# A change to a kernel

A Trainium2 kernel in Tile for eight cores. Each change is traced through the code before it is run; then its result is given, and at the end why.

## The inputs

From the reference program:

~~~python
D_MODEL = 2048
BATCH = 1
SEQ = 256
DEPTH = 1
CHUNK = 64
D_BRANCH = D_MODEL // 2
HEAD_DIM = 64
RWKV_HEADS = D_BRANCH // HEAD_DIM
ATTN_HEADS = D_BRANCH // HEAD_DIM
LORA_DECAY = 64
LORA_ICLR = 64
DECAY_SCALE = 0.606531
PAST_CHUNKS = 8
PAST = PAST_CHUNKS * CHUNK
BAND = (PAST_CHUNKS + 1) * CHUNK
REL_CLIP = 256
N_BRANCH = 2
NORM_EPS = 1e-6
GN_EPS = 64e-5
IN_SIZES = (D_BRANCH,) * 8 + (D_MODEL,) * 2
D_IN = sum(IN_SIZES)
kernel_name = "hybrid_rwkv7_chunkattn_gated_block"
_first_inputs = setup_float32
_narrow_inputs = setup_float32
~~~

## The kernel

This version passes the check below. Lines that stand in the diff are not repeated here, as marked.

~~~python
from concourse import mybir
import concourse.bass as bass
BF = mybir.dt.bfloat16
F = mybir.dt.float32
A = mybir.AluOpType
AF = mybir.ActivationFunctionType
X = mybir.AxisListType.X
GROUPS = [list(range(8))]
DECAY = 0.606531
def input_shard_spec():
    a = ("core_a", "core_b", "hbm")
    return {
        "mu_rkv": (None, None, a),
        "w0": (None, a), "a0": (None, a), "k_k": (None, a), "k_a": (None, a),
        "ln_x_g": (None, a), "ln_x_b": (None, a),
        "w2": (None, None, a), "a2": (None, None, a),
        "r_k": (None, a, None), "rel_bias": (None, a, None),
        "w_branch_rwkv": (None, None, a), "w_branch_attn": (None, None, a),
        "b_merge": (None, None, a), "w_out": (None, None, a),
        "post_norm_g": (None, a),
    }
def kernel(tc, ins, outs):
    with tc.sbuf_pool(name="sb", bufs=1) as sb, tc.psum_pool(name="ps", bufs=1) as pp:
        _body(tc, ins, outs, sb, pp)
def _body(tc, ins, outs, sb, pp):
# ... lines 26 to 132 stand in the diff
    MU = lambda i: vec[:, i:i + 1]
    KK, KA, LG, LB = vec[:, 5:6], vec[:, 6:7], vec[:, 7:8], vec[:, 8:9]
    vec2 = T([128, 10], F, "vec2")
    V.tensor_scalar(vec2[:, 0:3], vec[:, 0:3], -1.0, 1.0, A.mult, A.add)
    V.tensor_scalar(vec2[:, 3:5], vec[:, 3:5], 0.5, None, A.mult)
    V.tensor_scalar(vec2[:, 5:6], KA, 0.5, None, A.mult)
    V.tensor_scalar(vec2[:, 6:7], KA, -0.5, 1.0, A.mult, A.add)
    bmh = T([128, 4], F, "bmh")
# ... lines 141 to 349 stand in the diff
            mm(ps[:, 0:128], MT[c][:], St[c][:], start=False)
# ... lines 351 to 366 stand in the diff
            n = 128 * (j + 1)
            bt_ = T([128, n], BF, f"bias{h}{j}")
            hi = 255 + 128 * j
            P.tensor_copy(bt_[:], bw[:, h, hi - n + 1:hi + 1][:, ::-1])
# ... lines 371 to 394 stand in the diff
            V.tensor_reduce(mx[:], sp[:, 0:n], X, A.max, negate=True)
            pr = T([128, n], BF, f"pr{h}{j}")
            rsum = T([128, 1], F, f"rsum{h}{j}")
            S.activation(pr[:], sp[:, 0:n], AF.Exp, bias=mx[:], accum_out=rsum[:])
# ... lines 399 to 505 stand in the diff
~~~

## The check

Each version is built for the chip and then run in the instruction-level simulator with its race detector on. The run must end, and the outputs must be finite and agree with the reference within bounds. A version can fail by a data race, a semaphore race, a deadlock, NaN or inf, wrong values, a read of memory that it has not written, or a refusal by the build. The simulator fills memory that was never written with NaN and refuses most reads of bytes that still belong to an earlier tile. Tile gives a tile its slot at its first write; tiles of one tag take their slots in the order in which the code first writes them, while other ready work may be reordered; a deadlock over slots is found when the kernel is built. The race detector takes semaphore waits and drains, with what follows from them, as order. Queue order serves between TensorE's matmuls and transposes, except in the row-tile case below; on another engine it does not order a compute instruction's write after an earlier compute instruction's read, whatever the distance. It also counts as data races, when nothing orders them, two engines on one PSUM bank and 32-partition quadrant, reads included; two matmuls from different row tiles of one tiling mode into one bank and quadrant; and two Pool instructions in which different Q7 cores both read or both write the same 16 partitions, the cores being counted from each operand's start partition. A wait on an engine's compute instruction covers its earlier compute instructions. Most reads of SBUF or PSUM bytes last written under another tensor's name are refused, padding included.

## Change 1, to the kernel above

~~~diff
--- before.py
+++ after.py
@@ -26,107 +26,157 @@
     nc = tc.nc
     V, S, P, PE = nc.vector, nc.scalar, nc.gpsimd, nc.tensor
     out = outs[0]
-    TAGS = {"junk": "big", "res": "big", "hT": "hT", "evo": "hT", "w_r": "wr", "evr": "wr", "w_k": "wk", "eva": "wk",
-            "w_mr": "wmr", "evm": "wmr"}
+    TAGS = {"w_r": "wr", "evr0": "wr", "w_k": "wk", "eva": "wk", "w_v": "wv", "evr1": "wv",
+            "w_mr": "wmr", "evm0": "wmr", "w_ma": "wma", "evm1": "wma", "w_qa": "wqa", "evo0": "wqa", "w_ka": "wka", "evo1": "wka",
+            "junk": "junk", "res0": "junk"}
     def T(shape, dt, name):
         return sb.tile(shape, dt, name=name, tag=TAGS.get(name, name))
-    def PS(tag, dt=F, bufs=2):
-        return pp.tile([128, 512 if dt == F else 1024], dt, name=tag, tag=tag, bufs=bufs)
+    BUFS = {"c": 4, "pj": 2, "at": 2}
+    def PS(tag, dt=F):
+        return pp.tile([128, 512 if dt == F else 1024], dt, name=tag, tag=tag, bufs=BUFS[tag])
     def mm(o, l, r, start=True, stop=True, **k):
         PE.matmul(o, l, r, start=start, stop=stop, **k)
     pid = nc.sync.partition_id()
-    pida = nc.scalar.partition_id()
     x = T([128, 2, 2048], BF, "x")
     xv = ins["x"][0].rearrange("(t p) d -> p t d", p=128)
     nc.sync.dma_start(out=x[:, 0], in_=xv[:, 0])
-    nc.scalar.dma_start(out=x[:, 1], in_=xv[:, 1])
+    nc.sync.dma_start(out=x[:, 1], in_=xv[:, 1])
     g16 = T([128, 16], BF, "g16")
-    nc.sync.dma_start(out=g16[:], in_=ins["pre_norm_g"][0].rearrange("(p k) -> p k", p=128))
+    nc.scalar.dma_start(out=g16[:], in_=ins["pre_norm_g"][0].rearrange("(p k) -> p k", p=128))
     muwa = T([128, 2, 16], BF, "muwa")
-    nc.sync.dma_start(out=muwa[:], in_=ins["mu_wa"][0].rearrange("b (p k) -> p b k", p=128))
+    nc.scalar.dma_start(out=muwa[:], in_=ins["mu_wa"][0].rearrange("b (p k) -> p b k", p=128))
+    w1a1 = T([128, 2, 16, 64], BF, "w1a1")
+    nc.sync.dma_start(out=w1a1[:, 0], in_=ins["w1"][0].rearrange("(p k) c -> p k c", p=128))
+    nc.sync.dma_start(out=w1a1[:, 1], in_=ins["a1"][0].rearrange("(p k) c -> p k c", p=128))
     rows = T([32, 128], BF, "rows")
     nc.sync.dma_start(out=rows[0:3, :], in_=ins["mu_rkv"][0])
     for i, n in enumerate(["w0", "a0", "k_k", "k_a", "ln_x_g", "ln_x_b"]):
-        (nc.sync if i % 2 else nc.scalar).dma_start(out=rows[3 + i:4 + i, :], in_=ins[n][:, :])
+        nc.sync.dma_start(out=rows[3 + i:4 + i, :], in_=ins[n][:, :])
     nc.sync.dma_start(out=rows[9:10, :], in_=ins["r_k"].rearrange("o h n -> o (h n)"))
-    nc.scalar.dma_start(out=rows[10:14, :], in_=ins["b_merge"][0].rearrange("b (t p) -> (b t) p", p=128))
-    w1a1 = T([128, 16, 2, 64], BF, "w1a1")
-    nc.sync.dma_start(out=w1a1[:, :, 0, :], in_=ins["w1"][0].rearrange("(p k) c -> p k c", p=128))
-    nc.scalar.dma_start(out=w1a1[:, :, 1, :], in_=ins["a1"][0].rearrange("(p k) c -> p k c", p=128))
+    nc.sync.dma_start(out=rows[10:14, :], in_=ins["b_merge"][0].rearrange("b (t p) -> (b t) p", p=128))
+    wv = ins["w_in"][0].rearrange("(p k) c -> p k c", p=128)
+    wg = {}
+    def load_w(name, j):
+        wg[name] = T([128, 16, 128], BF, "w_" + name)
+        nc.sync.dma_start(out=wg[name][:], in_=wv[:, :, bass.ds(pid * 128 + j * 1024, 128)])
+    load_w("k", 1)
     w2a2 = T([128, 128], BF, "w2a2")
     nc.sync.dma_start(out=w2a2[0:64, :], in_=ins["w2"][0])
-    nc.scalar.dma_start(out=w2a2[64:128, :], in_=ins["a2"][0])
-    wv = ins["w_in"][0].rearrange("(p k) c -> p k c", p=128)
-    wg = {}
-    def load_w(name, j, eng, p):
-        wg[name] = T([128, 16, 128], BF, "w_" + name)
-        eng.dma_start(out=wg[name][:], in_=wv[:, :, bass.ds(p * 128 + j * 1024, 128)])
-    load_w("r", 0, nc.sync, pid)
-    load_w("k", 1, nc.scalar, pida)
-    load_w("v", 2, nc.sync, pid)
-    load_w("qa", 4, nc.scalar, pida)
-    load_w("ka", 5, nc.sync, pid)
-    load_w("va", 6, nc.scalar, pida)
+    nc.sync.dma_start(out=w2a2[64:128, :], in_=ins["a2"][0])
+    load_w("v", 2)
+    load_w("r", 0)
+    load_w("qa", 4)
+    load_w("ka", 5)
     bw = T([128, 2, 384], BF, "bw")
     rb = ins["rel_bias"]
     for h in range(2):
         rbv = rb[0, h:h + 1, 1:2]
         nc.sync.dma_start(out=bw[:, h, :], in_=bass.AP(rbv.tensor, rbv.offset, [[1, 128], [1, 384]]))
-    load_w("za", 7, nc.sync, pid)
-    load_w("zr", 3, nc.scalar, pida)
-    for n, j, e, p in (("mr", 0, nc.sync, pid), ("ma", 1, nc.scalar, pida)):
+    load_w("va", 6)
+    load_w("zr", 3)
+    load_w("za", 7)
+    wb = {}
+    def load_m(n, j):
         wg[n] = T([128, 16, 256], BF, "w_" + n)
-        e.dma_start(out=wg[n][:], in_=wv[:, :, bass.ds(p * 256 + 8192 + j * 2048, 256)])
-    wb = {}
-    for n, key, e in (("a", "w_branch_attn", nc.sync), ("r", "w_branch_rwkv", nc.scalar)):
+        nc.sync.dma_start(out=wg[n][:], in_=wv[:, :, bass.ds(pid * 256 + 8192 + j * 2048, 256)])
+    def load_b(n, key):
         wb[n] = T([128, 8, 256], BF, "wb_" + n)
-        e.dma_start(out=wb[n][:], in_=ins[key][0].rearrange("(r p) c -> p r c", p=128))
+        nc.sync.dma_start(out=wb[n][:], in_=ins[key][0].rearrange("(r p) c -> p r c", p=128))
+    load_m("ma", 1)
+    load_b("a", "w_branch_attn")
+    load_m("mr", 0)
+    load_b("r", "w_branch_rwkv")
     wo = T([128, 16, 256], BF, "wo")
     nc.sync.dma_start(out=wo[:], in_=ins["w_out"][0].rearrange("(k p) c -> p k c", p=128))
     gpb = T([128, 256], BF, "gpb")
     gpv = ins["post_norm_g"]
-    nc.scalar.dma_start(out=gpb[:], in_=gpv[0:1, :].to_broadcast([128, 256]))
+    nc.sync.dma_start(out=gpb[:], in_=gpv[0:1, :].to_broadcast([128, 256]))
+    ones = T([128, 128], BF, "ones")
     ident = T([128, 128], BF, "ident")
+    V.memset(ones[:], 1.0)
+    P.affine_select(ident[:], ones[:], [[-1, 128]], A.is_equal, 0.0, base=0, channel_multiplier=1)
     onesf = T([128, 128], F, "onesf")
+    V.memset(onesf[:], 1.0)
     identf = T([128, 128], F, "identf")
-    P.memset(onesf[:], 1.0)
-    ones = T([128, 128], BF, "ones")
-    P.memset(ones[:], 1.0)
-    P.affine_select(ident[:], ones[:], [[-1, 128]], A.is_equal, 0.0, base=0, channel_multiplier=1)
-    P.affine_select(identf[:], onesf[:], [[-1, 128]], A.is_equal, 0.0, base=0, channel_multiplier=1)
+    V.tensor_copy(identf[:], ident[:])
     neghalf = T([128, 2], F, "neghalf")
-    P.memset(neghalf[:], -0.5)
+    V.memset(neghalf[:], -0.5)
     bones = T([128, 128], BF, "bones")
-    P.memset(bones[:], 0.0)
-    P.memset(bones[0:64, 0:64], 1.0)
-    P.memset(bones[64:128, 64:128], 1.0)
+    V.memset(bones[:], 0.0)
+    V.memset(bones[0:64, 0:64], 1.0)
+    V.memset(bones[64:128, 64:128], 1.0)
     hsel = T([128, 2], BF, "hsel")
-    P.memset(hsel[:], 0.0)
-    P.memset(hsel[0:64, 0:1], 1.0)
-    P.memset(hsel[64:128, 1:2], 1.0)
+    V.memset(hsel[:], 0.0)
+    V.memset(hsel[0:64, 0:1], 1.0)
+    V.memset(hsel[64:128, 1:2], 1.0)
+    zeros = T([128, 128], BF, "zeros")
+    V.memset(zeros[:], 0.0)
     cmat = T([128, 128], BF, "cmat")
     V.scalar_tensor_tensor(cmat[:], bones[:], -1.0 / 64, ident[:], A.mult, A.add)
-    mskT = T([128, 2, 128], BF, "mskT")
-    P.affine_select(mskT[:, 0, :], bones[:], [[1, 128]], A.is_gt, 0.0, base=0, channel_multiplier=-1)
-    P.affine_select(mskT[:, 1, :], bones[:], [[1, 128]], A.is_ge, 0.0, base=0, channel_multiplier=-1)
+    identc2 = T([128, 2, 64], BF, "identc2")
+    for i in range(2):
+        V.tensor_tensor(identc2[:, i], ident[:, 0:64], ident[:, 64:128], A.add)
     lev = [1, 2, 4, 8, 16, 32]
+    mfull = T([128, 128], BF, "mfull")
     lm = {}
+    mskT = T([128, 2, 64], BF, "mskT")
+    for i, op in ((0, A.is_gt), (1, A.is_ge)):
+        mf = T([128, 128], BF, f"mf{i}")
+        P.affine_select(mf[:], bones[:], [[1, 128]], op, 0.0, base=0, channel_multiplier=-1)
+        V.tensor_tensor(mskT[:, i, :], mf[:, 0:64], mf[:, 64:128], A.add)
     for b in lev:
-        m = T([128, 128], BF, f"lm{b}")
+        m = T([128, 128], BF, f"lmf{b}")
         nb = 64 // b
         m4 = m[:].rearrange("p (n h b) -> p n h b", h=2, b=b)
-        P.memset(m[:], 0.0)
-        P.memset(m4[:, :, 1, :], 1.0)
+        V.memset(m[:], 0.0)
+        V.memset(m4[:, :, 1, :], 1.0)
         P.affine_select(m[:].rearrange("p (n c) -> p n c", c=2 * b), m[:].rearrange("p (n c) -> p n c", c=2 * b),
                         [[-2 * b, nb], [0, 2 * b]], A.is_ge, 0.0, base=0, channel_multiplier=1)
         P.affine_select(m[:].rearrange("p (n c) -> p n c", c=2 * b), m[:].rearrange("p (n c) -> p n c", c=2 * b),
                         [[2 * b, nb], [0, 2 * b]], A.is_ge, 0.0, base=b - 1, channel_multiplier=-1)
-        lm[b] = m
-    rst = T([128, 256], F, "rst")
-    P.memset(rst[:], 1.0)
-    P.memset(rst[:].rearrange("p (c t) -> p c t", t=64)[:, :, 0:1], 0.0)
-    P.memset(rows[:], 0.0) if False else None
-    vps = PS("gen", BF, 4)
+        lm[b] = T([128, 64], BF, f"lm{b}")
+        V.tensor_tensor(lm[b][:], m[:, 0:64], m[:, 64:128], A.add)
+    rst = T([128, 4, 65], F, "rst")
+    V.memset(rst[:], 1.0)
+    V.memset(rst[:, :, 0:1], 0.0)
+    hT = T([128, 16, 256], BF, "hT")
+    g32 = T([128, 16], F, "g32")
+    V.tensor_copy(g32[:], g16[:])
+    for j in range(2):
+        for q in range(2):
+            tp = PS("c", BF)
+            tpv = tp[:].rearrange("p (k t) -> p k t", k=8)
+            for kk in range(8):
+                PE.transpose(tpv[:, kk, :], x[:, j, 8 * q + kk::16], ident[:])
+            if q == 0:
+                V.tensor_tensor(hT[:, 0:8, 128 * j:128 * j + 128], tpv,
+                                g16[:, 0:8].unsqueeze(2).to_broadcast([128, 8, 128]), A.mult)
+            else:
+                for kk in range(8):
+                    S.activation(hT[:, 8 + kk, 128 * j:128 * j + 128], tpv[:, kk, :], AF.Copy, scale=g32[:, 8 + kk:9 + kk])
+    wd = T([128, 16, 2, 64], BF, "wd")
+    wc = T([128, 16, 2, 64], BF, "wc")
+    for b in range(2):
+        V.tensor_tensor(wd[:, :, b, :], w1a1[:, b], muwa[:, b, :].unsqueeze(2).to_broadcast([128, 16, 64]), A.mult)
+        V.tensor_tensor(wc[:, :, b, :], w1a1[:, b], wd[:, :, b, :], A.subtract)
+    ssq = T([128, 2, 2], F, "ssq")
+    junk = T([128, 2, 2048], BF, "junk")
+    for j in range(2):
+        S.activation(junk[:, j, 0:1024], x[:, j, 0:1024], AF.Square, accum_out=ssq[:, 0, j:j + 1])
+        V.scalar_tensor_tensor(junk[:, j, 1024:2048], x[:, j, 1024:2048], 1.0, x[:, j, 1024:2048], A.mult, A.mult,
+                               accum_out=ssq[:, 1, j:j + 1])
+    rstd = T([128, 2], F, "rstd")
+    V.tensor_tensor(rstd[:], ssq[:, 0], ssq[:, 1], A.add)
+    V.tensor_scalar(rstd[:], rstd[:], 1.0 / 2048, 1e-6, A.mult, A.add)
+    P.tensor_tensor(rstd[:], rstd[:], neghalf[:], A.pow)
+    dg = T([128, 2, 128], F, "dg")
+    for j in range(2):
+        V.tensor_scalar(dg[:, j, :], identf[:], rstd[:, j:j + 1], None, A.mult)
+    rps = PS("c")
+    mm(rps[:, 0:256], onesf[:], dg[:].rearrange("p a b -> p (a b)"))
+    rbc = T([128, 256], F, "rbc")
+    S.activation(rbc[:], rps[:, 0:256], AF.Copy)
+    vps = PS("at", BF)
     PE.transpose(vps[:, 0:14], rows[0:14, :], ident[0:14, 0:14])
     vec = T([128, 14], F, "vec")
     V.tensor_copy(vec[:], vps[:, 0:14])
@@ -141,209 +191,221 @@
     V.tensor_scalar(bmh[:], vec[:, 10:14], 0.5, None, A.mult)
     rkones = T([128, 128], BF, "rkones")
     V.tensor_scalar(rkones[:], bones[:], vec[:, 9:10], None, A.mult)
-    wd = T([128, 16, 2, 64], BF, "wd")
-    for b in range(2):
-        P.tensor_tensor(wd[:, :, b, :], w1a1[:, :, b, :], muwa[:, b, :].unsqueeze(2).to_broadcast([128, 16, 64]), A.mult)
-    ssq = T([128, 2], F, "ssq")
-    junk = T([128, 2, 2048], BF, "junk")
-    S.activation(junk[:, 0], x[:, 0], AF.Square, accum_out=ssq[:, 0:1])
-    S.activation(junk[:, 1], x[:, 1], AF.Square, accum_out=ssq[:, 1:2])
-    rstd = T([128, 2], F, "rstd")
-    P.tensor_scalar(rstd[:], ssq[:], 1.0 / 2048, 1e-6, A.mult, A.add)
-    P.tensor_tensor(rstd[:], rstd[:], neghalf[:], A.pow)
-    dg = T([128, 2, 128], F, "dg")
-    for j in range(2):
-        P.tensor_scalar(dg[:, j, :], identf[:], rstd[:, j:j + 1], None, A.mult)
-    rps = PS("gen", F, 4)
-    mm(rps[:, 0:256], onesf[:], dg[:].rearrange("p a b -> p (a b)"))
-    rbc = T([128, 256], F, "rbc")
-    V.tensor_copy(rbc[:], rps[:, 0:256])
-    hT = T([128, 16, 256], BF, "hT")
-    for q in range(4):
-        tp = PS("gen", BF, 4)
-        tpv = tp[:].rearrange("p (k t) -> p k t", k=4)
-        for kk in range(4):
-            for j in range(2):
-                PE.transpose(tpv[:, kk, 128 * j:128 * j + 128], x[:, j, 4 * q + kk::16], ident[:])
-        V.tensor_tensor(hT[:, 4 * q:4 * q + 4, :], tpv,
-                        g16[:, 4 * q:4 * q + 4].unsqueeze(2).to_broadcast([128, 4, 256]), A.mult)
     def proj(ps_ap, w, c0=0):
         for k in range(16):
             mm(ps_ap, w[:, k, c0:c0 + 128], hT[:, k, :], start=(k == 0), stop=(k == 15))
-    lps = PS("pj", F, 2)
-    for i, w in enumerate((w1a1, wd)):
-        for k in range(16):
-            mm(lps[:, 256 * i:256 * i + 256], w[:, k].rearrange("p a b -> p (a b)"), hT[:, k, :], start=(k == 0), stop=(k == 15))
-    lba = T([128, 2, 257], F, "lba")
-    P.memset(lba[:, :, 0:1], 0.0)
-    V.tensor_tensor(lba[:, :, 1:257], lps[:].rearrange("p (a t) -> p a t", a=2), rbc[:].unsqueeze(1).to_broadcast([128, 2, 256]), A.mult)
+    lba = T([128, 257], F, "lba")
+    V.memset(lba[:, 0:1], 0.0)
     lt = T([128, 256], F, "lt")
-    V.tensor_tensor(lt[:], lba[:, 1, 0:256], lba[:, 1, 1:257], A.subtract)
-    V.tensor_tensor(lt[:], lt[:], lba[:, 0, 1:257], A.add)
+    lp1 = PS("pj")
+    for k in range(16):
+        mm(lp1[:, 0:256], wd[:, k].rearrange("p b c -> p (b c)"), hT[:, k, :], start=(k == 0), stop=(k == 15))
+    lp0 = PS("pj")
+    for k in range(16):
+        mm(lp0[:, 0:256], wc[:, k].rearrange("p b c -> p (b c)"), hT[:, k, :], start=(k == 0), stop=(k == 15))
+    V.tensor_tensor(lba[:, 1:257], lp1[:, 0:256], rbc[:], A.mult)
+    V.tensor_tensor(lt[:], lp0[:, 0:256], rbc[:], A.mult)
+    V.tensor_tensor(lt[:], lt[:], lba[:, 0:256], A.add)
     lsb = T([128, 256], BF, "lsb")
     S.activation(lsb[0:64, :], lt[0:64, :], AF.Tanh)
-    V.tensor_copy(lsb[64:128, :], lt[64:128, :])
-    l2 = [PS("gen", F, 4), PS("gen", F, 4)]
+    S.activation(lsb[64:128, :], lt[64:128, :], AF.Copy)
+    l2 = PS("c"), PS("c")
     mm(l2[0][:, 0:256], w2a2[0:64, :], lsb[0:64, :])
     mm(l2[1][:, 0:256], w2a2[64:128, :], lsb[64:128, :])
     tw = T([128, 256], F, "tw")
-    ta = T([128, 256], F, "ta")
+    ta = T([128, 256], BF, "ta")
     S.activation(tw[:], l2[0][:, 0:256], AF.Tanh, scale=0.5, bias=vec2[:, 3:4])
     S.activation(ta[:], l2[1][:, 0:256], AF.Tanh, scale=0.5, bias=vec2[:, 4:5])
-    lw = T([128, 256], F, "lw")
-    V.tensor_scalar(lw[:], tw[:], -DECAY / 2, -DECAY / 2, A.mult, A.add)
-    Lc = T([128, 256], F, "Lc")
-    V.tensor_tensor_scan(Lc[:], rst[:], lw[:], 0.0, A.mult, A.add)
-    Lp = T([128, 256], F, "Lp")
-    P.tensor_tensor(Lp[:], Lc[:], lw[:], A.subtract)
-    Le = T([128, 256], F, "Le")
-    Lc4 = Lc[:].rearrange("p (c t) -> p c t", t=64)
-    V.tensor_tensor(Le[:].rearrange("p (c t) -> p c t", t=64), Lc4[:, :, 63:64].to_broadcast([128, 4, 64]), Lc4, A.subtract)
-    eP, eI, eV, eE = (T([128, 256], F, n) for n in ("eP", "eI", "eV", "eE"))
-    S.activation(eV[:], Lp[:], AF.Exp)
-    S.activation(eI[:], Lc[:], AF.Exp, scale=-1.0)
-    S.activation(eP[:], Lc[:], AF.Exp)
-    S.activation(eE[:], Le[:], AF.Exp)
-    rkv = {}
-    for i, n in enumerate("kvr"):
+    lw = T([128, 4, 65], F, "lw")
+    V.memset(lw[:, :, 0:1], 0.0)
+    V.tensor_scalar(lw[:, :, 1:65], tw[:].rearrange("p (c t) -> p c t", t=64), -DECAY / 2, -DECAY / 2, A.mult, A.add)
+    L5 = T([128, 4, 65], F, "L5")
+    fl = lambda t: t.rearrange("p c t -> p (c t)")
+    V.tensor_tensor_scan(fl(L5[:]), fl(rst[:]), fl(lw[:]), 0.0, A.mult, A.add)
+    c4 = lambda t: t.rearrange("p (c t) -> p c t", t=64)
+    eP, eI, eV = (T([128, 256], BF, n) for n in ("eP", "eI", "eV"))
+    PC = T([128, 4], F, "PC")
+    S.activation(c4(eI[:]), L5[:, :, 1:65], AF.Exp, scale=-1.0)
+    S.activation(c4(eV[:]), L5[:, :, 0:64], AF.Exp)
+    S.activation(PC[:], L5[:, :, 64], AF.Exp)
+    S.activation(c4(eP[:]), L5[:, :, 1:65], AF.Exp)
+    def shifted(n):
         idx = "rkv".index(n)
-        ps = PS("pj", F, 2)
+        ps = PS("pj")
         proj(ps[:, 0:256], wg[n])
         raw = T([128, 257], F, "raw_" + n)
-        P.memset(raw[:, 0:1], 0.0)
+        V.memset(raw[:, 0:1], 0.0)
         V.tensor_tensor(raw[:, 1:257], ps[:, 0:256], rbc[:], A.mult)
         tmp = T([128, 256], F, "tmp_" + n)
         S.activation(tmp[:], raw[:, 1:257], AF.Copy, scale=vec2[:, idx:idx + 1])
-        t = T([128, 256], BF if n == "v" else F, "t_" + n)
+        t = T([128, 256], BF, "t_" + n)
         V.scalar_tensor_tensor(t[:], raw[:, 0:256], MU(idx), tmp[:], A.mult, A.add)
-        rkv[n] = t
-    r, k, v = rkv["r"], rkv["k"], rkv["v"]
+        return t
+    k = shifted("k")
     sq = T([128, 256], BF, "sq")
     S.activation(sq[:], k[:], AF.Square, scale=KK)
-    sps = PS("gen", F, 4)
+    sps = PS("c")
     for j in range(2):
         mm(sps[:, 2 * j:2 * j + 2], sq[:, 128 * j:128 * j + 128], hsel[:])
     nn = T([128, 4], F, "nn")
     V.tensor_scalar(nn[:], sps[:, 0:4], 1e-24, -2.0, A.max, A.mult)
     V.reciprocal(nn[:], nn[:])
-    kkr, kf, k2, bb = (T([128, 256], F, n) for n in ("kkr", "kf", "k2", "bb"))
+    kkr, kf, k2, bb = (T([128, 256], BF, n) for n in ("kkr", "kf", "k2", "bb"))
     V.tensor_scalar(kkr[:], k[:], KK, None, A.mult)
-    P.tensor_scalar(kf[:], ta[:], vec2[:, 5:6], vec2[:, 6:7], A.mult, A.add)
+    V.tensor_scalar(kf[:], ta[:], vec2[:, 5:6], vec2[:, 6:7], A.mult, A.add)
+    V.scalar_tensor_tensor(bb[:], ta[:], 1.0, kkr[:], A.add, A.mult)
+    AR = T([128, 2, 256], BF, "AR")
+    bt, kt, be, ke, rk = (T([128, 256], BF, n) for n in ("bt", "kt", "be", "ke", "rk"))
+    V.tensor_tensor(AR[:, 0, :], kkr[:], eV[:], A.mult)
+    V.tensor_tensor(bt[:], bb[:], eI[:], A.mult)
+    HF = [slice(0, 64), slice(64, 128)]
+    LabT = T([128, 2, 2, 64], BF, "LabT")
+    def prod(l, i):
+        pvs = []
+        for h in range(2):
+            ps = PS("c")
+            pv = ps[:, 0:128].rearrange("p (j t) -> p j t", j=2)
+            for j in range(2):
+                for f in range(2):
+                    cs = slice(128 * j + 64 * f, 128 * j + 64 * f + 64)
+                    mm(pv[HF[f], j, :], l[HF[h], cs], AR[HF[h], i, cs])
+            pvs.append(pv)
+        return pvs
+    pvs = prod(bt, 0)
+    for j in range(2):
+        for h in range(2):
+            n1 = nn[:, 2 * j + h:2 * j + h + 1]
+            if h == 0:
+                S.activation(LabT[:, j, h, :], pvs[h][:, j, :], AF.Copy, scale=n1)
+            else:
+                V.tensor_scalar(LabT[:, j, h, :], pvs[h][:, j, :], n1, None, A.mult)
+    LT = {}
+    lab4 = LabT[:].rearrange("p j h t -> p (j h) t")
+    for b in lev:
+        LT[b] = T([128, 2, 2, 64], BF, f"LT{b}")
+        e = V if b in (1, 2, 4) else P
+        e.tensor_tensor(LT[b][:].rearrange("p j h t -> p (j h) t"), lab4, lm[b][:].unsqueeze(1).to_broadcast([128, 4, 64]), A.mult)
+    TT1 = T([128, 2, 2, 64], BF, "TT1")
+    V.tensor_tensor(TT1[:].rearrange("p j h t -> p j (h t)"), LT[1][:].rearrange("p j h t -> p j (h t)"),
+                    identc2[:].rearrange("p h t -> p (h t)").unsqueeze(1).to_broadcast([128, 2, 128]), A.add)
+    Tc, TTc = {}, {}
+    for j in range(2):
+        ps = PS("c")
+        for h in range(2):
+            for f in range(2):
+                mm(ps[HF[f], 64 * h:64 * h + 64], TT1[HF[f], j, h, :], identc2[HF[f], 0, :])
+        t1 = T([128, 2, 64], BF, f"T1_{j}")
+        pv = ps[:, 0:128].rearrange("p (h t) -> p h t", h=2)
+        if j:
+            S.activation(t1[:], pv, AF.Copy)
+        else:
+            V.tensor_copy(t1[:], pv)
+        Tc[j], TTc[j] = t1[:], TT1[:, j]
+    for b in lev[1:]:
+        last = b == lev[-1]
+        for j in range(2):
+            xps = PS("c")
+            mm(xps[:, 0:128], ident[:], identc2[:].rearrange("p h t -> p (h t)"), stop=False)
+            for h in range(2):
+                for f in range(2):
+                    mm(xps[HF[f], 64 * h:64 * h + 64], LT[b][HF[f], j, h, :], Tc[j][HF[f], h, :], start=False, stop=(h == 1))
+            xs = T([128, 2, 64], BF, f"X{b}_{j}")
+            pv = xps[:, 0:128].rearrange("p (h t) -> p h t", h=2)
+            if j:
+                S.activation(xs[:], pv, AF.Copy)
+            else:
+                V.tensor_copy(xs[:], pv)
+            tps = PS("c")
+            for h in range(2):
+                for f in range(2):
+                    mm(tps[HF[f], 128 + 64 * h:192 + 64 * h], xs[HF[f], h, :], TTc[j][HF[f], h, :])
+            if not last:
+                for h in range(2):
+                    for f in range(2):
+                        mm(tps[HF[f], 64 * h:64 * h + 64], TTc[j][HF[f], h, :], xs[HF[f], h, :])
+            tt = T([128, 2, 2, 64], BF, f"TTn{b}_{j}")
+            o, i = (tt[:, 1], tps[:, 128:256].rearrange("p (h t) -> p h t", h=2)) if last else \
+                (tt[:], tps[:, 0:256].rearrange("p (a h t) -> p a h t", a=2, h=2))
+            if j:
+                S.activation(o, i, AF.Copy)
+            else:
+                V.tensor_copy(o, i)
+            Tc[j], TTc[j] = tt[:, 0], tt[:, 1]
+    v = shifted("v")
     V.tensor_tensor(k2[:], k[:], kf[:], A.mult)
-    V.scalar_tensor_tensor(bb[:], ta[:], 1.0, kkr[:], A.add, A.mult)
-    AR = T([128, 2, 2, 128], BF, "AR")
-    v2 = lambda t: t[:].rearrange("p (j t) -> p j t", j=2)
-    V.tensor_tensor(AR[:, :, 0, :], v2(kkr), v2(eV), A.mult)
-    P.tensor_tensor(AR[:, :, 1, :], v2(r), v2(eP), A.mult)
-    bt, kt, be, ke, rk = (T([128, 256], BF, n) for n in ("bt", "kt", "be", "ke", "rk"))
-    V.tensor_tensor(bt[:], bb[:], eI[:], A.mult)
     V.tensor_tensor(kt[:], k2[:], eI[:], A.mult)
-    P.tensor_tensor(be[:], bb[:], eE[:], A.mult)
-    P.tensor_tensor(ke[:], k2[:], eE[:], A.mult)
+    pcb = PC[:].unsqueeze(2).to_broadcast([128, 4, 64])
+    P.tensor_tensor(c4(be[:]), c4(bt[:]), pcb, A.mult)
+    P.tensor_tensor(c4(ke[:]), c4(kt[:]), pcb, A.mult)
+    r = shifted("r")
+    V.tensor_tensor(AR[:, 1, :], r[:], eP[:], A.mult)
     P.tensor_tensor(rk[:], r[:], k2[:], A.mult)
-    TR, TRT, LB_, LK_, Wm, Bn, Kn, Vn = {}, {}, {}, {}, {}, {}, {}, {}
-    LrbT, LrkT = {}, {}
+    Wm, Bn, Kn, Vn = {}, {}, {}, {}
+    LakT = T([128, 2, 2, 64], BF, "LakT")
+    LrbT = T([128, 2, 2, 64], BF, "LrbT")
+    LrkT = T([128, 2, 2, 64], BF, "LrkT")
+    ms = lambda i: mskT[:, i, :].unsqueeze(1).to_broadcast([128, 2, 64])
+    pvs = prod(kt, 0)
+    for h in range(2):
+        V.tensor_tensor(LakT[:, :, h, :], pvs[h], ms(0), A.mult)
     for j in range(2):
         js = slice(128 * j, 128 * j + 128)
-        LbT = T([128, 2, 2, 128], BF, f"LbT{j}")
-        LkT = T([128, 2, 2, 128], BF, f"LkT{j}")
-        for h in range(2):
-            hs = slice(64 * h, 64 * h + 64)
-            ps = PS("gen", F, 4)
-            psv = ps[:].rearrange("p (x b t) -> p x b t", x=2, b=2)
-            mm(psv[:, 0].rearrange("p b t -> p (b t)"), bt[hs, js], AR[hs, j].rearrange("p b t -> p (b t)"))
-            mm(psv[:, 1].rearrange("p b t -> p (b t)"), kt[hs, js], AR[hs, j].rearrange("p b t -> p (b t)"))
-            V.scalar_tensor_tensor(LbT[:, h], psv[:, 0], nn[:, 2 * j + h:2 * j + h + 1], mskT[:], A.mult, A.mult)
-            V.tensor_tensor(LkT[:, h], psv[:, 1], mskT[:], A.mult)
-        LB_[j], LK_[j] = LbT, LkT
-        tp = PS("gen", F, 4)
-        mm(tp[:, 0:128], AR[:, j, 0, :], ident[:])
+        tp = PS("c")
+        mm(tp[:, 0:128], AR[:, 0, js], ident[:])
         mm(tp[:, 128:256], be[:, js], ident[:])
         mm(tp[:, 256:384], ke[:, js], ident[:])
         mm(tp[:, 384:512], v[:, js], cmat[:])
         W = T([128, 2, 128], BF, f"W{j}")
+        kv = T([128, 2, 128], BF, f"kvn{j}")
+        S.activation(kv[:], tp[:, 256:512].rearrange("p (a b) -> p a b", a=2), AF.Copy)
         S.activation(W[:, :, 0:64], tp[:, 0:128].rearrange("p (h d) -> p h d", h=2), AF.Copy)
         bn = T([128, 2, 64], BF, f"bn{j}")
         for h in range(2):
             S.activation(bn[:, h, :], tp[:, 128 + 64 * h:192 + 64 * h], AF.Copy, scale=nn[:, 2 * j + h:2 * j + h + 1])
-        kv = T([128, 2, 128], BF, f"kvn{j}")
-        S.activation(kv[:], tp[:, 256:512].rearrange("p (a b) -> p a b", a=2), AF.Copy)
         Kn[j], Vn[j] = kv[:, 0, :], kv[:, 1, :]
         Bn[j] = bn[:].rearrange("p h d -> p (h d)")
         Wm[j] = W
-        lv = PS("gen", F, 4)
-        for h in range(2):
-            mm(lv[:, 64 * h:64 * h + 64], LkT[:, h, 0, :], Vn[j][:, 64 * h:64 * h + 64])
+        lv = PS("c")
+        for h in range(2):
+            for f in range(2):
+                mm(lv[HF[f], 64 * h:64 * h + 64], LakT[HF[f], j, h, :], Vn[j][HF[f], HF[h]])
         V.tensor_copy(W[:, :, 64:128], lv[:, 0:128].rearrange("p (h d) -> p h d", h=2))
-    ident2 = ident[:].unsqueeze(1).to_broadcast([128, 2, 128])
-    Tc, TTc = {}, {}
-    for j in range(2):
-        for b in lev:
-            LTl = T([128, 2, 128], BF, f"LT{b}_{j}")
-            P.tensor_tensor(LTl[:], LB_[j][:, :, 0, :], lm[b][:].unsqueeze(1).to_broadcast([128, 2, 128]), A.mult)
-            if b == 1:
-                TT = T([128, 2, 128], BF, f"TT{b}_{j}")
-                V.tensor_tensor(TT[:], LTl[:], ident2, A.add)
-                ps = PS("inv", F, 2)
-                for h in range(2):
-                    mm(ps[:, 128 * h:128 * h + 128], TT[:, h, :], ident[:])
-                Tn = T([128, 2, 128], BF, f"T{b}_{j}")
-                S.activation(Tn[:], ps[:, 0:256].rearrange("p (h t) -> p h t", h=2), AF.Copy)
-                Tc[j], TTc[j] = Tn, TT
-                continue
-            xps = PS("inv", F, 2)
-            for h in range(2):
-                mm(xps[:, 128 * h:128 * h + 128], LTl[:, h, :], Tc[j][:, h, :])
-            xs = T([128, 2, 128], BF, f"X{b}_{j}")
-            V.tensor_copy(xs[:], xps[:, 0:256].rearrange("p (h t) -> p h t", h=2))
-            last = b == lev[-1]
-            tps = PS("inv", F, 2)
-            for h in range(2):
-                o = tps[:, 256 + 128 * h:384 + 128 * h]
-                mm(o, ident[:], TTc[j][:, h, :], stop=False)
-                mm(o, xs[:, h, :], TTc[j][:, h, :], start=False)
-            if not last:
-                for h in range(2):
-                    o = tps[:, 128 * h:128 + 128 * h]
-                    mm(o, ident[:], Tc[j][:, h, :], stop=False)
-                    mm(o, TTc[j][:, h, :], xs[:, h, :], start=False)
-            tt = T([128, 2, 2, 128], BF, f"TTn{b}_{j}")
-            if last:
-                S.activation(tt[:, 1], tps[:, 256:512].rearrange("p (h t) -> p h t", h=2), AF.Copy)
-            else:
-                S.activation(tt[:], tps[:].rearrange("p (a h t) -> p a h t", a=2, h=2), AF.Copy)
-            Tc[j], TTc[j] = tt[:, 0], tt[:, 1]
-    G, H, ZT, dPC = {}, {}, {}, {}
-    for j in range(2):
-        ps = PS("gen", F, 4)
-        for h in range(2):
-            mm(ps[:, 128 * h:128 * h + 128], TTc[j][:, h, :], Wm[j][:, h, :])
+    pvs = prod(bt, 1)
+    for j in range(2):
+        for h in range(2):
+            V.scalar_tensor_tensor(LrbT[:, j, h, :], pvs[h][:, j, :], nn[:, 2 * j + h:2 * j + h + 1], mskT[:, 1, :], A.mult, A.mult)
+    pvs = prod(kt, 1)
+    for h in range(2):
+        V.tensor_tensor(LrkT[:, :, h, :], pvs[h], ms(1), A.mult)
+    G, H, ZT = {}, {}, {}
+    flat = lambda t: t.rearrange("p h d -> p (h d)")
+    dps = {}
+    for c in (1, 2):
+        dps[c] = T([128, 128], BF, f"dp{c}")
+        P.tensor_scalar(dps[c][:], ident[:], PC[:, c:c + 1], None, A.mult)
+    for j in range(2):
+        ps = PS("c")
+        for h in range(2):
+            for f in range(2):
+                mm(ps[HF[f], 128 * h:128 * h + 128], TTc[j][HF[f], h, :], Wm[j][HF[f], h, :])
         gh = T([128, 2, 2, 64], BF, f"GH{j}")
-        V.tensor_copy(gh[:].rearrange("p a h d -> p h a d"), ps[:, 0:256].rearrange("p (h a d) -> p h a d", h=2, a=2))
+        gv, pv = gh[:].rearrange("p a h d -> p h a d"), ps[:, 0:256].rearrange("p (h a d) -> p h a d", h=2, a=2)
+        if j:
+            S.activation(gv, pv, AF.Copy)
+        else:
+            V.tensor_copy(gv, pv)
         G[j], H[j] = gh[:, 0], gh[:, 1]
-        zp = PS("gen", F, 4)
-        mm(zp[:, 0:128], ident[:], AR[:, j, 1, :], stop=False)
-        for h in range(2):
-            mm(zp[64 * h:64 * h + 64, 0:128], G[j][:, h, :], LB_[j][:, h, 1, :], start=False)
-        z = T([128, 128], BF, f"ZT{j}")
-        S.activation(z[:], zp[:, 0:128], AF.Copy)
-        ZT[j] = z
     MT, St = {}, {}
-    flat = lambda t: t.rearrange("p h d -> p (h d)")
     for c in range(3):
-        j, rs = c // 2, slice(64 * (c % 2), 64 * (c % 2) + 64)
+        j, rs = c // 2, HF[c % 2]
         if c > 0:
-            dp = T([128, 128], BF, f"dp{c}")
-            P.tensor_scalar(dp[:], ident[:], eP[:, 64 * c + 63:64 * c + 64], None, A.mult)
-            ps = PS("gen", F, 4)
-            mm(ps[:, 0:128], ident[:], dp[:], stop=False)
+            ps = PS("c")
+            mm(ps[:, 0:128], ident[:], dps[c][:], stop=False)
             mm(ps[:, 0:128], flat(G[j][rs]), Bn[j][rs], start=False)
             m = T([128, 128], BF, f"MT{c}")
             V.tensor_tensor(m[:], ps[:, 0:128], bones[:], A.mult)
             MT[c] = m
-    for c in range(3):
-        j, rs = c // 2, slice(64 * (c % 2), 64 * (c % 2) + 64)
-        ps = PS("gen", F, 4)
+        ps = PS("c")
         mm(ps[:, 0:128], Bn[j][rs], flat(H[j][rs]), stop=False)
         mm(ps[:, 0:128], Kn[j][rs], Vn[j][rs], start=False, stop=(c == 0))
         if c > 0:
@@ -351,16 +413,57 @@
         s = T([128, 128], BF, f"St{c + 1}")
         V.tensor_tensor(s[:], ps[:, 0:128], bones[:], A.mult)
         St[c + 1] = s
-    def silu(n):
-        ps = PS("pj", F, 2)
-        proj(ps[:, 0:256], wg[n])
-        zs = T([128, 256], F, "zs_" + n)
-        V.tensor_tensor(zs[:], ps[:, 0:256], rbc[:], A.mult)
-        th = T([128, 256], F, "th_" + n)
-        S.activation(th[:], zs[:], AF.Tanh, scale=0.5)
-        o = T([128, 256], F, "sl_" + n)
-        V.scalar_tensor_tensor(o[:], th[:], 1.0, zs[:], A.add, A.mult)
-        return o
+    for j in range(2):
+        z = T([128, 128], BF, f"ZT{j}")
+        for f in range(2):
+            zp = PS("c")
+            mm(zp[:, 0:64], ident[:], AR[:, 1, 128 * j + 64 * f:128 * j + 64 * f + 64], stop=False)
+            for h in range(2):
+                mm(zp[HF[h], 0:64], G[j][HF[f], h, :], LrbT[HF[f], j, h, :], start=False)
+            S.activation(z[:, HF[f]], zp[:, 0:64], AF.Copy)
+        ZT[j] = z
+    yr = T([128, 256], BF, "yr")
+    epsg = {}
+    ynT = {}
+    for j in range(2):
+        yp = PS("c")
+        mm(yp[:, 0:128], zeros[:], ident[:], stop=False)
+        for f in range(2):
+            for h in range(2):
+                o = yp[HF[f], HF[h]]
+                mm(o, LrkT[HF[f], j, h, :], Vn[j][HF[f], HF[h]], start=False, stop=False)
+                mm(o, LrbT[HF[f], j, h, :], H[j][HF[f], h, :], start=False, stop=(j == 0 and f == 0 and h == 1))
+        for f in range(2):
+            c = 2 * j + f
+            if c > 0:
+                mm(yp[HF[f], 0:128], ZT[j][:, HF[f]], St[c][:], start=False)
+        gss = T([128, 2], F, f"gss{j}")
+        ysq = T([128, 2, 64], BF, f"ysq{j}")
+        for h in range(2):
+            S.activation(ysq[:, h, :], yp[:, HF[h]], AF.Square, scale=0.125, accum_out=gss[:, h:h + 1])
+        V.tensor_scalar(gss[:], gss[:], 64e-5, None, A.add)
+        P.tensor_tensor(gss[:], gss[:], neghalf[:], A.pow)
+        yn = T([128, 128], BF, f"yn{j}")
+        V.tensor_scalar(yn[:, 0:64], yp[:, 0:64], gss[:, 0:1], None, A.mult)
+        S.activation(yn[:, 64:128], yp[:, 64:128], AF.Copy, scale=gss[:, 1:2])
+        ytp = PS("c", BF)
+        PE.transpose(ytp[:, 0:128], yn[:], ident[:])
+        ynT[j] = ytp
+        if j == 0:
+            zr = _silu(nc, T, PS, proj, wg, rbc, "zr")
+            bps = PS("at")
+            mm(bps[:, 0:256], rkones[:], rk[:])
+            bv = T([128, 256], F, "bv")
+            V.tensor_tensor(bv[:], bps[:, 0:256], v[:], A.mult)
+            V.scalar_tensor_tensor(bv[:], bv[:], LB, zr[:], A.add, A.mult)
+            gs = T([128, 256], F, "gs")
+            V.tensor_scalar(gs[:], zr[:], LG, None, A.mult)
+        js = slice(128 * j, 128 * j + 128)
+        t1 = T([128, 128], F, f"t1{j}")
+        V.tensor_tensor(t1[:], ytp[:, 0:128], gs[:, js], A.mult)
+        V.tensor_tensor(yr[:, js], t1[:], bv[:, js], A.add)
+    evr = [T([128, 8, 128], BF, f"evr{j}") for j in range(2)]
+    yrj = [yr[:, 0:128], yr[:, 128:256]]
     bias = {}
     for h in range(2):
         for j in range(2):
@@ -371,24 +474,24 @@
             P.memset(bt_[0:64, n - 64:n], -1e30)
             bias[h, j] = bt_
     qT, kT = T([128, 256], BF, "qT"), T([128, 256], BF, "kT")
-    ps = PS("pj", F, 2)
+    ps = PS("pj")
     proj(ps[:, 0:256], wg["qa"])
     V.scalar_tensor_tensor(qT[:], ps[:, 0:256], 0.125, rbc[:], A.mult, A.mult)
-    ps = PS("pj", F, 2)
+    ps = PS("pj")
     proj(ps[:, 0:256], wg["ka"])
     V.tensor_tensor(kT[:], ps[:, 0:256], rbc[:], A.mult)
     va = T([128, 2, 128], BF, "va")
     for j in range(2):
-        ps = PS("pj", F, 2)
+        ps = PS("pj")
         for kb in range(16):
             mm(ps[:, 0:128], hT[:, kb, 128 * j:128 * j + 128], wg["va"][:, kb, :], start=(kb == 0), stop=(kb == 15))
         S.activation(va[:, j, :], ps[:, 0:128], AF.Copy, scale=rstd[:, j:j + 1])
     PT = T([128, 2, 2, 256], BF, "PT")
     for h in range(2):
-        hs = slice(64 * h, 64 * h + 64)
+        hs = HF[h]
         for j in range(2):
             n = 128 * (j + 1)
-            sp = PS("gen", F, 4)
+            sp = PS("at")
             mm(sp[:, 0:n], qT[hs, 128 * j:128 * j + 128], kT[hs, 0:n], stop=False)
             mm(sp[:, 0:n], ident[:], bias[h, j][:], start=False)
             mx = T([128, 1], F, f"mx{h}{j}")
@@ -399,107 +502,89 @@
             V.reciprocal(rsum[:], rsum[:])
             pn = T([128, n], BF, f"pn{h}{j}")
             V.tensor_scalar(pn[:], pr[:], rsum[:], None, A.mult)
-            tp = PS("gen", BF, 4)
+            tp = PS("at", BF)
             for kt_ in range(j + 1):
                 PE.transpose(tp[:, 128 * kt_:128 * kt_ + 128], pn[:, 128 * kt_:128 * kt_ + 128], ident[:])
-            V.tensor_copy(PT[:, h, 0:j + 1, 128 * j:128 * j + 128], tp[:, 0:n].rearrange("p (k q) -> p k q", q=128))
-    za = silu("za")
-    op_ = PS("gen", F, 4)
+            S.activation(PT[:, h, 0:j + 1, 128 * j:128 * j + 128], tp[:, 0:n].rearrange("p (k q) -> p k q", q=128), AF.Copy)
+    za = _silu(nc, T, PS, proj, wg, rbc, "za")
+    op_ = PS("at")
     for h in range(2):
-        hs = slice(64 * h, 64 * h + 64)
+        hs = HF[h]
         mm(op_[hs, 0:256], va[:, 0, hs], PT[:, h, 0, :], stop=False)
         mm(op_[hs, 128:256], va[:, 1, hs], PT[:, h, 1, 128:256], start=False)
     ya = T([128, 256], BF, "ya")
     V.scalar_tensor_tensor(ya[:], op_[:, 0:256], 0.5, za[:], A.mult, A.mult)
     eva = T([128, 8, 256], BF, "eva")
-    _bcast(tc, eva, ya, "R p t -> S p R t")
-    zr = silu("zr")
-    bps = PS("gen", F, 4)
-    mm(bps[:, 0:256], rkones[:], rk[:])
-    bv = T([128, 256], F, "bv")
-    V.tensor_tensor(bv[:], bps[:, 0:256], v[:], A.mult)
-    V.scalar_tensor_tensor(bv[:], bv[:], LB, zr[:], A.add, A.mult)
-    gs = T([128, 256], F, "gs")
-    V.tensor_scalar(gs[:], zr[:], LG, None, A.mult)
-    bones64 = T([128, 128], BF, "bones64")
-    P.tensor_scalar(bones64[:], bones[:], 1.0 / 64, None, A.mult)
-    yr = T([128, 256], BF, "yr")
-    epsg = T([128, 1], F, "epsg")
-    P.memset(epsg[:], 64e-5)
-    for j in range(2):
-        js = slice(128 * j, 128 * j + 128)
-        yp = PS("gen", F, 4)
-        for h in range(2):
-            hs = slice(64 * h, 64 * h + 64)
-            mm(yp[hs, 0:128], H[j][:, h, :], LB_[j][:, h, 1, :], stop=False)
-            mm(yp[hs, 0:128], Vn[j][:, hs], LK_[j][:, h, 1, :], start=False, stop=False)
-        for c in (2 * j, 2 * j + 1):
-            if c > 0:
-                cs = slice(64 * (c % 2), 64 * (c % 2) + 64)
-                mm(yp[:, cs], St[c][:], ZT[j][:, cs], start=False, stop=(c % 2 == 1))
-        ysq = T([128, 128], BF, f"ysq{j}")
-        S.activation(ysq[:], yp[:, 0:128], AF.Square)
-        vp = PS("gen", F, 4)
-        mm(vp[:, 0:128], bones64[:], ysq[:])
-        sd = T([128, 128], F, f"sd{j}")
-        S.activation(sd[:], vp[:, 0:128], AF.Sqrt, bias=epsg[:])
-        V.reciprocal(sd[:], sd[:])
-        t1 = T([128, 128], F, f"t1{j}")
-        V.tensor_tensor(t1[:], yp[:, 0:128], gs[:, js], A.mult)
-        V.tensor_tensor(t1[:], t1[:], sd[:], A.mult)
-        V.tensor_tensor(yr[:, js], t1[:], bv[:, js], A.add)
-    evr = T([128, 8, 256], BF, "evr")
-    _bcast(tc, evr, yr, "R p t -> S p R t")
+    _bcast(tc, eva, ya[:], "R p t -> S p R t", "a")
+    for j in range(2):
+        _bcast(tc, evr[j], yrj[j], "R p t -> S p R t", f"r{j}")
     tg = {}
-    for bi, n in enumerate(("mr", "ma")):
+    for bi, n in ((1, "ma"), (0, "mr")):
+        g_ = T([128, 2, 256], F, f"tg{n}")
         for ct in range(2):
-            ps = PS("pj", F, 2)
+            ps = PS("pj")
             proj(ps[:, 0:256], wg[n], 128 * ct)
             g = T([128, 256], F, f"g{n}{ct}")
             V.tensor_tensor(g[:], ps[:, 0:256], rbc[:], A.mult)
-            t = T([128, 256], F, f"tg{n}{ct}")
-            S.activation(t[:], g[:], AF.Tanh, scale=0.5, bias=bmh[:, 2 * bi + ct:2 * bi + ct + 1])
-            tg[n, ct] = t
-    mg = T([128, 2, 256], BF, "mg")
+            S.activation(g_[:, ct], g[:], AF.Tanh, scale=0.5, bias=bmh[:, 2 * bi + ct:2 * bi + ct + 1])
+        tg[n] = g_
+    P.tensor_scalar(tg["mr"][:], tg["mr"][:], 0.5, 0.5, A.mult, A.add)
+    ua = T([128, 2, 256], F, "ua")
     for ct in range(2):
-        ps = PS("gen", F, 4)
+        ps = PS("pj")
         for R in range(8):
             mm(ps[:, 0:256], wb["a"][:, R, 128 * ct:128 * ct + 128], eva[:, R, :], start=(R == 0), stop=(R == 7))
-        ua = T([128, 256], F, f"ua{ct}")
-        V.scalar_tensor_tensor(ua[:], tg["ma", ct][:], 1.0, ps[:, 0:256], A.add, A.mult)
-        ps = PS("gen", F, 4)
-        for R in range(8):
-            mm(ps[:, 0:256], wb["r"][:, R, 128 * ct:128 * ct + 128], evr[:, R, :], start=(R == 0), stop=(R == 7))
-        ur = T([128, 256], F, f"ur{ct}")
-        V.scalar_tensor_tensor(ur[:], tg["mr", ct][:], 1.0, ps[:, 0:256], A.add, A.mult)
-        V.scalar_tensor_tensor(mg[:, ct, :], ur[:], 0.5, ua[:], A.mult, A.add)
-    evm = T([128, 8, 2, 256], BF, "evm")
-    _bcast(tc, evm, mg, "R p c t -> S p R c t")
-    om = T([128, 2, 258], BF, "om")
-    for j in range(2):
-        ps = PS("gen", F, 4)
+        V.scalar_tensor_tensor(ua[:, ct], tg["ma"][:, ct], 1.0, ps[:, 0:256], A.add, A.mult)
+    for j in range(2):
+        js = slice(128 * j, 128 * j + 128)
+        ps = PS("at")
+        pv = ps[:, 0:256].rearrange("p (c t) -> p c t", c=2)
+        for ct in range(2):
+            for R in range(8):
+                mm(pv[:, ct, :], wb["r"][:, R, 128 * ct:128 * ct + 128], evr[j][:, R, :], start=(R == 0), stop=(R == 7))
+        ur = T([128, 2, 128], F, f"ur{j}")
+        V.tensor_tensor(ur[:], pv, tg["mr"][:, :, js], A.mult)
+        mg = T([128, 2, 128], BF, f"mg{j}")
+        V.tensor_tensor(mg[:], ur[:], ua[:, :, js], A.add)
+        evm = T([128, 8, 2, 128], BF, f"evm{j}")
+        _bcast(tc, evm, mg[:], "R p c t -> S p R c t", f"m{j}")
+        om = T([128, 258], BF, f"om{j}")
+        ps = PS("at")
         for q in range(16):
-            mm(ps[:, 0:256], evm[:, q // 2, q % 2, 128 * j:128 * j + 128], wo[:, q, :], start=(q == 0), stop=(q == 15))
+            mm(ps[:, 0:256], evm[:, q // 2, q % 2, :], wo[:, q, :], start=(q == 0), stop=(q == 15))
         jk = T([128, 256], BF, f"jk{j}")
         sc = T([128, 1], F, f"sc{j}")
         S.activation(jk[:], ps[:, 0:256], AF.Square, scale=0.5, accum_out=sc[:])
-        V.tensor_copy(om[:, j, 256:257], sc[:])
-        V.tensor_tensor(om[:, j, 257:258], sc[:], om[:, j, 256:257], A.subtract)
-        V.scalar_tensor_tensor(om[:, j, 0:256], ps[:, 0:256], 0.5, gpb[:], A.mult, A.mult)
-    evo = T([128, 8, 2, 258], BF, "evo")
-    _bcast(tc, evo, om, "R p j c -> S p R j c")
-    tot = T([128, 2], F, "tot")
-    for j in range(2):
-        V.tensor_reduce(tot[:, j:j + 1], evo[:, :, j, 256:258], mybir.AxisListType.XY, A.add)
-    P.tensor_scalar(tot[:], tot[:], 1.0 / 2048, 1e-6, A.mult, A.add)
-    P.tensor_tensor(tot[:], tot[:], neghalf[:], A.pow)
-    res = T([128, 2, 2048], BF, "res")
-    for j in range(2):
-        V.scalar_tensor_tensor(res[:, j].rearrange("p (r c) -> p r c", r=8), evo[:, :, j, 0:256], tot[:, j:j + 1],
-                               x[:, j].rearrange("p (r c) -> p r c", r=8), A.mult, A.add)
-        (nc.sync if j else nc.scalar).dma_start(out=out[0, 128 * j:128 * j + 128, :], in_=res[:, j])
-def _bcast(tc, dst, src, pat):
-    with tc.collective(replica_groups=GROUPS, shared_outs=[dst[:]], sems=1) as cc:
+        V.scalar_tensor_tensor(om[:, 0:256], ps[:, 0:256], 0.5, gpb[:], A.mult, A.mult)
+        V.tensor_copy(om[:, 256:257], sc[:])
+        V.tensor_tensor(om[:, 257:258], sc[:], om[:, 256:257], A.subtract)
+        evo = T([128, 8, 258], BF, f"evo{j}")
+        _bcast(tc, evo, om[:], "R p c -> S p R c", f"o{j}")
+        tot = T([128, 1], F, f"tot{j}")
+        V.tensor_reduce(tot[:], evo[:, :, 256:258], mybir.AxisListType.XY, A.add)
+        V.tensor_scalar(tot[:], tot[:], 1.0 / 2048, 1e-6, A.mult, A.add)
+        P.tensor_tensor(tot[:], tot[:], neghalf[:, 0:1], A.pow)
+        for half in range(2):
+            res = T([128, 4, 256], BF, f"res{j}{half}")
+            if half == 0:
+                V.tensor_scalar(res[:], evo[:, 0:4, 0:256], tot[:], None, A.mult)
+            else:
+                S.activation(res[:], evo[:, 4:8, 0:256], AF.Copy, scale=tot[:])
+            hc = slice(1024 * half, 1024 * half + 1024)
+            V.tensor_tensor(res[:].rearrange("p r c -> p (r c)"), res[:].rearrange("p r c -> p (r c)"), x[:, j, hc], A.add)
+            (nc.sync if half == 0 else nc.scalar).dma_start(out=out[0, 128 * j:128 * j + 128, hc], in_=res[:].rearrange("p r c -> p (r c)"))
+def _silu(nc, T, PS, proj, wg, rbc, n):
+    ps = PS("pj")
+    proj(ps[:, 0:256], wg[n])
+    zs = T([128, 256], F, "zs_" + n)
+    nc.vector.tensor_tensor(zs[:], ps[:, 0:256], rbc[:], A.mult)
+    th = T([128, 256], F, "th_" + n)
+    nc.scalar.activation(th[:], zs[:], AF.Tanh, scale=0.5)
+    o = T([128, 256], F, "sl_" + n)
+    nc.vector.scalar_tensor_tensor(o[:], th[:], 1.0, zs[:], A.add, A.mult)
+    return o
+def _bcast(tc, dst, src, pat, stream):
+    with tc.collective(replica_groups=GROUPS, shared_outs=[dst[:]], sems=1, stream=stream) as cc:
         (s,) = cc.sems
-        inc = cc.remote_dma_broadcast_einops(dst[:], src[:], remote_sem=s, repeat=pat)
+        inc = cc.remote_dma_broadcast_einops(dst[:], src, remote_sem=s, repeat=pat)
         cc.wait_inc(s, inc, acquire=[dst[:]])
~~~

### Trace

1. Hunks in order.
- Setup: `TAGS` renamed; `PS` takes depths from `BUFS = {"c": 4, "pj": 2, "at": 2}`; loads move mostly to `nc.sync`; constants move from `P` to `V`; masks fold to 64 columns; norm and `hT` are computed earlier, with `junk` and `ssq` in halves.
- Middle: `wc` replaces the subtraction; decay scan is 65 wide (`L5`); bf16 operands; chunk products are 64x64 blocks (`prod`, `LabT`, `LrkT`, `LrbT`, `LakT`); the inverse uses an identity seed; `yp` becomes token-major with per-row group norm and a transpose.
- Tail: attention uses tag `at`; gather, merge, output projection and final norm split over `j`; `_bcast` takes `stream`; `_silu` is a function.

2. Banks. A tile is 512 fp32 or 1024 bf16, 2 KiB, one bank. 4 + 2 + 2 = 8 banks, exactly the eight on the core.

3. Could a tag's slots form a cycle? On `c`, `prod` holds two tiles, and each is evacuated by V or S before the next use needs more than four. In the `yr` loop, `yp` and `ytp` are live; `ytp` of j=0 waits for `gs`, which needs `zr` from `pj`, and that does not need `c`. `lp1` and `lp0` fill both `pj` slots and are read by the next V lines. `at` alternates score and transpose tiles, each with its own reader. No cycle.

4. SBUF tag sharing. `w_r`→`evr0`, `w_v`→`evr1`, `w_k`→`eva`, `w_mr`→`evm0`, `w_ma`→`evm1`, `w_qa`→`evo0`, `w_ka`→`evo1`. The readers of `w_ma` and `w_mr` are the `tg` projections, coded before the first `_bcast` of `evm`. `evo0` is 8·258·2 = 4128 bytes against 4096, so the slot is 4128. The names `res00` to `res11` miss the `res0` key and take their own 2 KiB tags. Large tiles come to about 100 KiB, well below the usable 208 KiB even with the many 1 KiB ones.

5. `hT`: for q=0 the slices are `x[:, j, kk::16]`, q=1 `8+kk::16`, 128 columns each; tpv is 8×128 = 1024 bf16. V fills k 0–7, S fills 8–15 with `g32`. All 16 are written for both j before a projection reads them. `g32` is fp32, copied from `g16`.

6. `rstd`: `ssq[:, 0, j]` comes from S over columns 0–1023, `ssq[:, 1, j]` from V over 1024–2047; their sum is the full row. Does `accum_out` on `scalar_tensor_tensor` add? The printed lines do not show it, and the Trainium skill does not say for this form; a multiply there would give wrong values. This remains a small risk.

7. Token shift in LoRA. Before: shift(D) − D + W. Now `wc = w1a1 - wd`, `lt = lp0·rbc + lba[:, 0:256]`, with `lba[:, 0:1]` zeroed. Same quantity.

8. Scan. `rst[:, :, 0]` = 0 and `lw[:, :, 0]` = 0, so the state at column 0 of each 65 is 0. `L5[..., 1:65]` is the inclusive sum, `0:64` the exclusive one, column 64 the chunk total. `be = bt·PC` gives bb·exp(Lend − Lc), as `eE` did. The largest exponent is 64·0.6065 ≈ 38.8, finite in bf16.

9. Folding. Each level block is 2b ≤ 64 wide, so one of the two 64-column halves is zero on every row and adding them is exact. The `mskT` source is `bones`, block diagonal, so the same holds.

10. Row tiles. In `prod`, h selects the row tile and f the output half; is one bank written by two row tiles? Each h has its own `PS("c")`, so a bank sees only one. In `xps`, `tps`, `lv`, GH and `yp`, row tile f writes only `HF[f]`: quadrants 0–1 or 2–3. In `zp`, both output halves come from row tile f, but a new `zp` is taken per f. The full-height seeds are another tiling mode, and the PSUM page of the Trainium skill says matmuls complete in program order.

11. Written bits. `xps`: the identity seed starts over all four quadrants, columns 0–127; block matmuls then add with `start=False`. `tps`: each block starts alone; a later start in a quadrant clears bits, not data, and nothing adds afterwards. `yp`: the zero seed covers 128×128, then both LrkT and LrbT terms and the state term add. `zp`: seed covers 0–63. Each evacuation reads written columns; for the last level only 128–255 are read, and only those are written.

12. Inverse. xs = I + LTᵀT; new TT = xsᵀTT = TT + XᵀTT; new T = TTᵀxs = T + TX. This equals the removed two-term form. `LabT` is unmasked, but every use multiplies by a level mask.

13. `yp` orientation. LrkTᵀVn gives [t, d]; `ZT[:, HF[f]]`ᵀ·`St[c]` gives [t, d]. For j=0, f=0 no state is added; c=1 uses `St[1]`, c=3 uses `St[3]`; all are written for c=0..2. v was centred by `cmat`. Square with scale 0.125 sums to the mean over 64, then 64e-5 is added and the power is −0.5. The transpose restores [d, t] for `gs` and `bv`.

14. Engines. Pool computes `ident`, the `mf` and `lmf` masks, `rstd`, `gss`, `be`, `ke`, `rk`, `LT[8..32]`, `dps`, the `bias` tiles, `tg["mr"]` and `tot`, all from and into SBUF. V's SBUF pairs start at partition 0. Matmul operand pairs share their start partition. V reads at most one PSUM tensor.

15. Tail. `tg["mr"]` becomes 0.5·tanh + 0.5 after both ct writes, so `ur + ua` equals the earlier 0.5·ur + ua. `pv` holds c×t at 128 each. `om[:, 256:258]` is written before its broadcast; `tot` reduces 8×2 values. `res` halves cover r 0–3 and 4–7, columns 0–1023 and 1024–2047; all of `out` is stored.

16. Collectives. Order: a, r0, r1, m0, o0, m1, o1, identical on every core, each with one own semaphore, its `wait_inc` and an `acquire` on the destination. Sources `yr[:, 0:128]` and so on match the destination shapes. Is a distinct `stream` accepted? No printed line decides it. `shared_outs` declares each destination, including those that reuse weight slots.

17. Removed waits: Pool memsets become V memsets, and the `pida` register leaves with its only loads; `pid` is used on `nc.sync` alone. Tile generates the semaphores for the rest.

18. Rounding: `k`, `kf`, `bb`, `r` and the exponentials are now bf16 before products that were bf16 anyway; each adds about 2⁻⁹ relative, so error grows modestly. Bounds are not printed.

19. No failure is found. The riskiest new access is the split-row-tile accumulation into one bank, closed by `HF[f]` on both operand and output, and by the separate `zp` per f. Residual risks are the V accumulator, added bf16 rounding and the seven streams. The forecast is a pass.

Verdict before the run: it passes the check (chance of passing: 77 in 100).

### Result

The version passed the check.

## Why change 1 passed

A near version failed with a data race:

~~~text
concourse.bass_interp.WorkerRaceCondition: Worker process crashed during simulation: 1 (exit code 1), 2 (exit code 1), 3 (exit code 1), 4 (exit code 1), 5 (exit code 1), 6 (exit code 1), 7 (exit code 1), 8 (exit code 1)
[cut]
~~~

From that version to this one:

~~~diff
--- before.py
+++ after.py
@@ -261,18 +261,23 @@
     HF = [slice(0, 64), slice(64, 128)]
     LabT = T([128, 2, 2, 64], BF, "LabT")
-    aps = PS("c")
-    apv = aps[:, 0:256].rearrange("p (j h t) -> p j h t", j=2, h=2)
-    for j in range(2):
-        for h in range(2):
-            for f in range(2):
-                cs = slice(128 * j + 64 * f, 128 * j + 64 * f + 64)
-                mm(apv[HF[f], j, h, :], bt[HF[h], cs], AR[HF[h], 0, cs])
+    def prod(l, i):
+        pvs = []
+        for h in range(2):
+            ps = PS("c")
+            pv = ps[:, 0:128].rearrange("p (j t) -> p j t", j=2)
+            for j in range(2):
+                for f in range(2):
+                    cs = slice(128 * j + 64 * f, 128 * j + 64 * f + 64)
+                    mm(pv[HF[f], j, :], l[HF[h], cs], AR[HF[h], i, cs])
+            pvs.append(pv)
+        return pvs
+    pvs = prod(bt, 0)
     for j in range(2):
         for h in range(2):
             n1 = nn[:, 2 * j + h:2 * j + h + 1]
             if h == 0:
-                S.activation(LabT[:, j, h, :], apv[:, j, h, :], AF.Copy, scale=n1)
+                S.activation(LabT[:, j, h, :], pvs[h][:, j, :], AF.Copy, scale=n1)
             else:
-                V.tensor_scalar(LabT[:, j, h, :], apv[:, j, h, :], n1, None, A.mult)
+                V.tensor_scalar(LabT[:, j, h, :], pvs[h][:, j, :], n1, None, A.mult)
     LT = {}
     lab4 = LabT[:].rearrange("p j h t -> p (j h) t")
@@ -340,17 +345,8 @@
     LrbT = T([128, 2, 2, 64], BF, "LrbT")
     LrkT = T([128, 2, 2, 64], BF, "LrkT")
-    ms = lambda i: mskT[:, i, :].unsqueeze(1).to_broadcast([128, 4, 64])
-    f4 = lambda t: t.rearrange("p j h t -> p (j h) t")
-    def prod(l, i):
-        ps = PS("c")
-        pv = ps[:, 0:256].rearrange("p (j h t) -> p j h t", j=2, h=2)
-        for j in range(2):
-            for h in range(2):
-                for f in range(2):
-                    cs = slice(128 * j + 64 * f, 128 * j + 64 * f + 64)
-                    mm(pv[HF[f], j, h, :], l[HF[h], cs], AR[HF[h], i, cs])
-        return pv
-    pv = prod(kt, 0)
-    V.tensor_tensor(f4(LakT[:]), f4(pv), ms(0), A.mult)
+    ms = lambda i: mskT[:, i, :].unsqueeze(1).to_broadcast([128, 2, 64])
+    pvs = prod(kt, 0)
+    for h in range(2):
+        V.tensor_tensor(LakT[:, :, h, :], pvs[h], ms(0), A.mult)
     for j in range(2):
         js = slice(128 * j, 128 * j + 128)
@@ -375,10 +371,11 @@
                 mm(lv[HF[f], 64 * h:64 * h + 64], LakT[HF[f], j, h, :], Vn[j][HF[f], HF[h]])
         V.tensor_copy(W[:, :, 64:128], lv[:, 0:128].rearrange("p (h d) -> p h d", h=2))
-    pv = prod(bt, 1)
-    for j in range(2):
-        for h in range(2):
-            V.scalar_tensor_tensor(LrbT[:, j, h, :], pv[:, j, h, :], nn[:, 2 * j + h:2 * j + h + 1], mskT[:, 1, :], A.mult, A.mult)
-    pv = prod(kt, 1)
-    V.tensor_tensor(f4(LrkT[:]), f4(pv), ms(1), A.mult)
+    pvs = prod(bt, 1)
+    for j in range(2):
+        for h in range(2):
+            V.scalar_tensor_tensor(LrbT[:, j, h, :], pvs[h][:, j, :], nn[:, 2 * j + h:2 * j + h + 1], mskT[:, 1, :], A.mult, A.mult)
+    pvs = prod(kt, 1)
+    for h in range(2):
+        V.tensor_tensor(LrkT[:, :, h, :], pvs[h], ms(1), A.mult)
     G, H, ZT = {}, {}, {}
     flat = lambda t: t.rearrange("p h d -> p (h d)")
@@ -418,11 +415,11 @@
         St[c + 1] = s
     for j in range(2):
-        zp = PS("c")
-        mm(zp[:, 0:128], ident[:], AR[:, 1, 128 * j:128 * j + 128], stop=False)
+        z = T([128, 128], BF, f"ZT{j}")
         for f in range(2):
+            zp = PS("c")
+            mm(zp[:, 0:64], ident[:], AR[:, 1, 128 * j + 64 * f:128 * j + 64 * f + 64], stop=False)
             for h in range(2):
-                mm(zp[HF[h], HF[f]], G[j][HF[f], h, :], LrbT[HF[f], j, h, :], start=False, stop=(f == 1))
-        z = T([128, 128], BF, f"ZT{j}")
-        S.activation(z[:], zp[:, 0:128], AF.Copy)
+                mm(zp[HF[h], 0:64], G[j][HF[f], h, :], LrbT[HF[f], j, h, :], start=False)
+            S.activation(z[:, HF[f]], zp[:, 0:64], AF.Copy)
         ZT[j] = z
     yr = T([128, 256], BF, "yr")
~~~

The easiest place to break was the set of 64x64 matmuls that share a PSUM bank. In `prod`, h picks the row tile through `l[HF[h], cs]`, and for each f both values of h write the same partitions `HF[f]`. `ps = PS("c")` inside `for h in range(2)` gives each row tile its own bank. `zp` is the mirror case: `G[j][HF[f], h, :]` makes f the row tile, so `zp = PS("c")` stands inside `for f in range(2)`.

The near version kept one `aps` or `ps` for both h, and one `zp` for both f, so two row tiles wrote different columns of one bank and quadrant. The rule comes from the stated check: two matmuls from different row tiles of one tiling mode into one bank and quadrant are a data race when nothing orders them. The PSUM page of the Trainium skill agrees, with measured error 1004 at four or more columns; these matmuls write 64.

The near message reads only `WorkerRaceCondition` and names no pair, so `aps`, the later `prod` tiles and `zp` are likely culprits; which was met first is not shown. In `xps`, `tps`, `lv` and `yp`, 64-row operands at `HF[f]` write only `HF[f]`, so their quadrants differ. The chip was not run.

The trace in hindsight. The forecast was right. Step 10 decided it: it asked whether one bank is written by two row tiles, and closed that with a separate `PS("c")` per h and a separate `zp` per f, which are the lines the near version lacked. Step 6 left open whether `accum_out` adds, and step 16 left open whether a distinct `stream` is accepted; the pass settles both for the build and simulator. Step 18 had no printed bounds to compare with; the pass shows that the added bf16 rounding stays inside them.

To carry over. When a change splits matmuls into 64-row blocks, list for each PSUM tile which operand partitions feed it and which quadrants it writes; two row tiles of one tiling mode that nothing orders need separate banks or separate quadrants, even where their columns differ.
